# A change to a kernel

A Trainium2 kernel in Tile for eight cores. Each change is traced through the code before it is run; then its result is given, and at the end why.

## The inputs

From the reference program:

~~~python
D_MODEL = 1024
BATCH = 1
SEQ = 2048
DEPTH = 1
GRID_W = 64
CTX_LEN = 256
N_HEADS = 8
HEAD_DIM = 64
D_ATTN = N_HEADS * HEAD_DIM
D_HYENA = 512
HYENA_ORDER = 2
FILTER_HIDDEN = 64
POS_BANDS = 16
POS_FEATS = 1 + 2 * POS_BANDS
DECAY_TARGET = 1e-2
DECAY_FAST_PCT = 0.3
DECAY_SLOW_PCT = 1.5
D_FF = 2816
CONV_WIDTH = 3
WIN_ROWS = 8
WIN_COLS = 16
ROPE_BASE = 10000.0
RMS_EPS = 1e-6
N_BRANCHES = 2
N_MOD = 6
D_IN = 3 * D_ATTN + (HYENA_ORDER + 1) * D_HYENA + N_BRANCHES * D_MODEL
kernel_name = 'hybrid_na_hyena_convffn_dit_block'
~~~

The reference program's inputs, by name, type and shape, before any split over the cores:

~~~text
x: bfloat16 [1, 2048, 1024]
c: bfloat16 [1, 1024]
ctx: bfloat16 [1, 256, 1024]
c_ctx: bfloat16 [1024]
w_mod: bfloat16 [1, 1024, 6144]
b_mod: bfloat16 [1, 6144]
norm_mix_pre: bfloat16 [1, 1024]
norm_mix_post: bfloat16 [1, 1024]
norm_ffn_pre: bfloat16 [1, 1024]
norm_ffn_post: bfloat16 [1, 1024]
w_in: bfloat16 [1, 1024, 5120]
b_in: bfloat16 [1, 5120]
na_rpb: bfloat16 [1, 8, 15, 31]
hy_conv_w: bfloat16 [1, 3, 1536]
hy_conv_b: bfloat16 [1, 1536]
hy_filt_w1: bfloat16 [1, 33, 64]
hy_filt_b1: bfloat16 [1, 64]
hy_filt_w2: bfloat16 [1, 64, 64]
hy_filt_b2: bfloat16 [1, 64]
hy_filt_w3: bfloat16 [1, 64, 1024]
hy_filt_b3: bfloat16 [1, 1024]
hy_sin_freq: bfloat16 [1, 2, 64]
hy_decay: bfloat16 [1, 2, 512]
hy_skip: bfloat16 [1, 512]
w_o_na: bfloat16 [1, 512, 1024]
w_o_hy: bfloat16 [1, 512, 1024]
w_out: bfloat16 [1, 1024, 1024]
ffn_w_up: bfloat16 [1, 1024, 5632]
ffn_conv_w: bfloat16 [1, 3, 5632]
ffn_conv_b: bfloat16 [1, 5632]
ffn_w_down: bfloat16 [1, 2816, 1024]
~~~

## The kernel

This version passes the check below.

~~~python
import math
import ml_dtypes
import numpy as np
import concourse.bass as bass
from concourse import mybir
BF = mybir.dt.bfloat16
F32 = mybir.dt.float32
AF = mybir.ActivationFunctionType
ALU = mybir.AluOpType
AX = mybir.AxisListType
NPBF = ml_dtypes.bfloat16
RG = [list(range(8))]
AXES = ("core_a", "core_b", "hbm")
NEG = -1.0e30
T = 256
W = 290
D = 1024
KD = 8
EPS = 1e-6
DBG = None
def input_shard_spec():
    return {
        "ctx": (None, AXES, None),
        "na_rpb": (None, AXES, None, None),
    }
_CONST_LAYOUT = {}
def _consts():
    two_pi = 2.0 * math.pi
    parts = {}
    parts["ident"] = np.eye(128)
    parts["ones"] = np.ones((128, 128))
    sq, pq, sk, pk = (np.zeros((128, 128)) for _ in range(4))
    for i in range(64):
        sq[i, i] = 1.0
        sk[64 + i, i] = 1.0
        if i % 32 < 16:
            pq[i + 16, i] = -1.0
            pk[64 + i + 16, i] = -1.0
        else:
            pq[i - 16, i] = 1.0
            pk[64 + i - 16, i] = 1.0
    for m in (sq, pq, sk, pk):
        m[:, 64:] = m[:, :64]
    parts["sq"], parts["pq"], parts["sk"], parts["pk"] = sq, pq, sk, pk
    k1 = np.arange(17)
    def stage1(n1s):
        ang = two_pi * np.outer(n1s, k1) / 32.0
        return np.stack([np.sin(ang), np.cos(ang), -np.sin(ang)], axis=1)
    f = stage1(np.arange(16))
    s1z = np.zeros((8, 16, 3, 17, 8))
    for c in range(8):
        s1z[c, :, :, :, c] = f
    parts["s1z"] = s1z.reshape(128, 408)
    f = stage1(np.arange(32)).reshape(2, 16, 3, 17)
    s1k = np.zeros((2, 4, 16, 3, 17, 4))
    for c in range(4):
        s1k[:, c, :, :, :, c] = f
    parts["s1k"] = s1k.reshape(128, 204)
    n1 = np.arange(16)
    e4 = np.zeros((32, 4, 4, 16))
    for j in range(32):
        if j <= 16:
            v = np.cos(two_pi * n1 * j / 32.0) * (1.0 if j in (0, 16) else 2.0)
        else:
            v = -2.0 * np.sin(two_pi * n1 * (j - 16) / 32.0)
        for c in range(4):
            e4[j, c, c, :] = v / 4096.0
    parts["e4"] = e4.reshape(128, 64)
    flip = np.zeros((128, 128))
    for p in range(64):
        flip[p, 63 - p] = 1.0
        flip[p, 64 + 63 - p] = 1.0
    parts["flip"] = flip
    qc = np.arange(64)[:, None]
    kc = np.arange(64)[None, :]
    cs = np.clip(qc - 8, 0, 48)
    m = np.where((kc >= cs) & (kc < cs + 16), 0.0, NEG)
    parts["colmask"] = np.concatenate([m, m], axis=0)
    off = 0
    _CONST_LAYOUT.clear()
    for name, a in parts.items():
        _CONST_LAYOUT[name] = (off, off + a.shape[1])
        off += a.shape[1]
    cb = np.concatenate(list(parts.values()), axis=1).astype(NPBF)
    n2 = np.arange(128)
    k2 = np.arange(128)
    th = two_pi * ((n2[:, None, None] * (k1[None, :, None] + 32 * k2[None, None, :])) % 4096) / 4096.0
    fwd = np.stack([np.cos(th), -np.sin(th)], axis=2).astype(NPBF)
    tht = np.transpose(th, (2, 1, 0))
    inv = np.stack([np.cos(tht), np.sin(tht)], axis=2).astype(NPBF)
    pos = np.arange(2048)
    row = (pos // 64).astype(np.float64)
    col = (pos % 64).astype(np.float64)
    invf = 10000.0 ** (-np.arange(16) / 16.0)
    ang = np.zeros((64, 2048))
    for i in range(64):
        ang[i] = (row if i < 32 else col) * invf[i % 16]
    rope = np.stack([np.cos(ang), np.sin(ang)], axis=1)
    rope = np.concatenate([rope, rope], axis=0).astype(NPBF)
    def feats(p):
        p = p.astype(np.float32)
        t = p / np.float32(2047)
        bands = np.linspace(1e-4, 15, 16).astype(np.float32)
        a = np.float32(2.0 * math.pi / 2048) * p[:, None] * bands[None, :]
        a = a.astype(np.float64)
        return np.concatenate([t[:, None], np.cos(a), -np.sin(a)], axis=1).T
    zf = np.concatenate(
        [feats(pos), feats((2048 - pos) % 2048), np.ones((1, 2048))], axis=0
    ).astype(np.float32)
    edge = np.ones((8, 2), np.float32)
    edge[0, 0] = 0.0
    edge[7, 1] = 0.0
    colf = np.zeros((128, 4), np.float32)
    colf[:, 0] = 1.0
    colf[:64, 0] = 0.125
    colf[:, 1] = np.where(np.arange(128) < 64, -1.0 / 2047, 1.0 / 2047)
    colf[:, 2] = np.where(np.arange(128) < 64, 0.0, -2048.0 / 2047)
    colf[:, 3] = EPS
    pair = np.zeros((128, 128), np.float32)
    for i in range(128):
        pair[i, i % 64] = 1.0
        pair[i, 64 + i % 64] = 1.0
    return dict(cb=cb, fwd=fwd, inv=inv, rope=rope, zf=zf, edge=edge, colf=colf, pair=pair)
def kernel(tc, ins, outs):
    nc = tc.nc
    C = _consts()
    dram = {k: nc.inline_tensor(v, name="cst_" + k) for k, v in C.items()}
    L = dict(_CONST_LAYOUT)
    out = outs[0]
    cst = tc.alloc_tile_pool(name="cst", bufs=1)
    w8p = tc.alloc_tile_pool(name="w8", bufs=4)
    act = tc.alloc_tile_pool(name="act", bufs=1)
    ps = tc.alloc_tile_pool(name="ps", bufs=1, space=bass.MemoryType.PSUM)
    drp = tc.alloc_tile_pool(name="drp", bufs=1, space=bass.MemoryType.DRAM)
    def mm_ps(name, dtype=F32, shape=None):
        return ps.tile(shape or [128, 512], dtype, name=name, tag="mm", bufs=4)
    def big_ps(name):
        return ps.tile([128, 1024], F32, name=name, tag="big", bufs=2)
    def dbg(name, t):
        if DBG is not None:
            DBG(tc, name, t)
    V, S, G, PE = nc.vector, nc.scalar, nc.gpsimd, nc.tensor
    order_ = tc.manual_schedule(engines={
        mybir.EngineType.SP, mybir.EngineType.Pool, mybir.EngineType.PE, mybir.EngineType.DVE, mybir.EngineType.Activation,
    })
    order_.__enter__()
    mall = act.tile([128, 8, 4], F32, name="mall")
    mallB = act.tile([128, 8, 4], F32, name="mallB")
    rAt, rBt, rCt = (act.tile([128, 8, T], BF, name="r" + n, tag="r" + n) for n in "ABC")
    rA, rB, rC = rAt[:], rBt[0:64], rCt[:]
    rV = act.tile([128, 8, 2, 64], BF, name="rV")
    rX = act.tile([64, 8, 32], BF, name="rX")
    rU = drp.tile([32, 8, 64], BF, name="rU")
    YR = act.tile([128, 8, 258], BF, name="YR")
    mid = tc.collective(
        replica_groups=RG, sems=9,
        shared_outs=[mall[:], mallB[:], rA, rB, rC, rV[:], rX[:], rU[:], YR[:]],
    )
    cc = mid.__enter__()
    semi = iter(cc.sems)
    def exchange(dst, src, **pattern):
        sem = next(semi)
        inc = cc.remote_dma_broadcast_einops(dst, src, remote_sem=sem, **pattern)
        cc.wait_inc(sem, inc, acquire=[dst])
    def a2a(dst, src):
        exchange(dst, src, rearrange="R p S f -> S p R f")
    RA_ = cst.tile([16, 128], BF, name="RA_")
    RB_ = cst.tile([120, 128], BF, name="RB_")
    def K(name, p0=0, p1=128):
        a, b = L[name]
        return cbt[p0:p1, a:b]
    ncb = C["cb"].shape[1]
    cbt = cst.tile([128, ncb], BF, name="cbt")
    rows = lambda src: src.rearrange("(a b) -> a b", b=128)
    x = ins["x"]
    xt = act.tile([128, 2, D], BF, name="xt", tag="a1")
    xh = act.tile([34, D], BF, name="xh", tag="xh")
    nc.scalar.dma_start(out=RA_[0:8], in_=rows(ins["c"][0, :]))
    nc.scalar.dma_start(out=RA_[8:16], in_=rows(ins["c_ctx"][:]))
    nc.scalar.dma_start(out=cbt[:, 0:256], in_=dram["cb"][:, 0:256])
    nc.scalar.dma_start(out=xh[1:33, :], in_=ins["ctx"][0])
    colf = cst.tile([128, 4], F32, name="colf")
    nc.scalar.dma_start(out=colf[:], in_=dram["colf"][:])
    pid = nc.sync.partition_id()
    nc.sync.dma_start(out=xt[:], in_=x[0, bass.ds(pid * T, T), :].rearrange("(a p) d -> p a d", p=128))
    wmv = ins["w_mod"][0].rearrange("(k p) n -> p k n", p=128)
    wma = act.tile([128, 8, 256], BF, name="wma", tag="FA")
    nc.sync.dma_start(out=xh[0:1, :], in_=x[0, bass.ds((pid * T + T) % 2048, 1), :])
    nc.sync.dma_start(out=xh[33:34, :], in_=x[0, bass.ds((pid * T + 2047) % 2048, 1), :])
    nc.sync.dma_start(out=wma[:], in_=wmv[:, :, bass.ds(pid * 256, 256)])
    zft = act.tile([67, 2048], F32, name="zft", tag="f8a")
    zf = zft[:]
    nc.sync.dma_start(out=zf, in_=dram["zf"][:])
    nc.sync.dma_start(out=RB_[72:120], in_=rows(ins["b_mod"][0, :]))
    for i, nm in enumerate(("norm_mix_pre", "norm_mix_post", "norm_ffn_pre", "norm_ffn_post")):
        nc.sync.dma_start(out=RB_[40 + 8 * i : 48 + 8 * i], in_=rows(ins[nm][0, :]))
    nc.sync.dma_start(out=RB_[0:40], in_=rows(ins["b_in"][0]))
    ident = K("ident")
    ones = K("ones")
    epsc = colf[:, 3:4]
    w1s = cst.tile([67, 128], BF, name="w1s")
    w2s = cst.tile([128, 128], BF, name="w2s")
    w3s = cst.tile([128, 128], BF, name="w3s")
    sfb = cst.tile([128, 2, 2, 64], BF, name="sfb")
    RC_ = cst.tile([16, 128], BF, name="RC_")
    RD_ = cst.tile([8, 128], BF, name="RD_")
    rp = cst.tile([15, 128], BF, name="rp")
    for t in (w1s, w2s, w3s, RC_, RD_, rp):
        V.memset(t[:], 0.0)
    two = lambda row: row.rearrange("o (e d) -> o e d", e=1)
    halves = lambda row: row.rearrange("o (e d) -> o e d", e=2)
    for l in range(2):
        nc.gpsimd.dma_start(out=sfb[:, l], in_=two(ins["hy_sin_freq"][0, l : l + 1, :]).broadcast_to([128, 2, 64]))
    for d in range(2):
        c0 = 64 * d
        nc.gpsimd.dma_start(out=w1s[33 * d : 33 * d + 33, c0 : c0 + 64], in_=ins["hy_filt_w1"][0])
    nc.gpsimd.dma_start(out=halves(w1s[66:67, :]), in_=two(ins["hy_filt_b1"][0:1, :]).broadcast_to([1, 2, 64]))
    nc.gpsimd.dma_start(out=rp[:, 48:79], in_=ins["na_rpb"][0, 0])
    iot = act.tile([128, 512], F32, name="iot", tag="zr")
    G.iota(iot[:], pattern=[[1, 512]], base=0, channel_multiplier=0, allow_small_or_imprecise_dtypes=True)
    gp = nc.gpsimd.partition_id()
    for d in range(2):
        c0 = 64 * d
        nc.gpsimd.dma_start(out=w2s[c0 : c0 + 64, c0 : c0 + 64], in_=ins["hy_filt_w2"][0])
        nc.gpsimd.dma_start(out=w3s[c0 : c0 + 64, c0 : c0 + 64], in_=ins["hy_filt_w3"][0, :, bass.ds(gp * 64 + 512 * d, 64)])
    nc.gpsimd.dma_start(out=halves(RC_[11:12, :]), in_=two(ins["hy_filt_b2"][0:1, :]).broadcast_to([1, 2, 64]))
    nc.gpsimd.dma_start(out=halves(RC_[12:13, :]), in_=two(ins["hy_sin_freq"][0, 1:2, :]).broadcast_to([1, 2, 64]))
    nc.gpsimd.dma_start(out=halves(RC_[8:9, :]), in_=halves(ins["hy_filt_b3"][0:1, :])[:, :, bass.ds(gp * 64, 64)])
    nc.gpsimd.dma_start(out=halves(RC_[9:10, :]), in_=ins["hy_decay"][0:1, :, bass.ds(gp * 64, 64)])
    nc.gpsimd.dma_start(out=RC_[10:11, 0:64], in_=ins["hy_skip"][0:1, bass.ds(gp * 64, 64)])
    S.preload_act_table_set("natural_log_exp_and_others")
    colA = cst.tile([128, 16], F32, name="colA")
    pt = mm_ps("pt", BF, [128, 1024])
    PE.transpose(pt[:, 0:16], RA_[:], ident[0:16, 0:16])
    V.tensor_copy(colA[:], pt[:, 0:16])
    sg = act.tile([128, 16], F32, name="sg")
    S.activation(sg[:], colA[:], AF.Exp, scale=-1.0)
    V.tensor_scalar(sg[:], sg[:], 1.0, None, ALU.add)
    V.reciprocal(sg[:], sg[:])
    ct = act.tile([128, 2, 8], BF, name="ct")
    V.tensor_tensor(ct[:].rearrange("p a b -> p (a b)"), sg[:], colA[:], ALU.mult)
    xT = act.tile([128, 8, W + 1], BF, name="xT")
    sqx = act.tile([128, 8, W], BF, name="sqx", tag="sq")
    pss = big_ps("pss")
    for k in range(8):
        p = mm_ps("px", BF, [128, 1024])
        for a in range(2):
            PE.transpose(p[:, 128 * a : 128 + 128 * a], xt[:, a, k * 128 : k * 128 + 128], ident)
        PE.transpose(p[:, 256:290], xh[:, k * 128 : k * 128 + 128], ident[0:34, 0:34])
        V.tensor_copy(xT[:, k, 1:291], p[:, 0:290])
        S.activation(sqx[:, k, :], xT[:, k, 1:291], AF.Square)
    pm = mm_ps("pm")
    for i in range(2):
        for k in range(8):
            PE.matmul(pm[:, 2 * i : 2 * i + 2], wma[:, k, i * 128 : i * 128 + 128], ct[:, :, k], start=(k == 0), stop=(k == 7))
    msend = act.tile([128, 4], F32, name="msend")
    V.tensor_copy(msend[:], pm[:, 0:4])
    exchange(mall[:], msend[:], repeat="R p f -> S p R f")
    for k in range(8):
        PE.matmul(pss[:, 0:W], ones, sqx[:, k, :], start=(k == 0), stop=(k == 7))
    w1f = act.tile([67, 128], F32, name="w1f")
    V.scalar_tensor_tensor(w1f[:], w1s[:], 1.0 / (2 * math.pi), sfb[0:67, 0].rearrange("p a b -> p (a b)"), ALU.mult, ALU.mult)
    V.tensor_copy(xT[:, :, 0], xT[:, :, 290])
    rst = act.tile([128, W], F32, name="rst")
    rsb = act.tile([128, W + 1], BF, name="rsb")
    S.activation(rst[:], pss[:, 0:W], AF.Ln, scale=1.0 / D, bias=epsc)
    S.activation(rsb[:, 1:291], rst[:], AF.Exp, scale=-0.5)
    V.tensor_copy(rsb[:, 0:1], rsb[:, 290:291])
    modA = act.tile([128, 16, 2], F32, name="modA")
    modB = act.tile([128, 32], F32, name="modB")
    rpd = drp.tile([15, 128], BF, name="rpd")
    nc.gpsimd.dma_start(out=rpd[:], in_=rp[:])
    cw, cbv = ins["hy_conv_w"], ins["hy_conv_b"]
    for r, lo, c0 in ((0, 1024, 0), (0, 0, 64), (4, 512, 0)):
        nc.gpsimd.dma_start(out=RD_[r : r + 3, c0 : c0 + 64], in_=cw[0, :, bass.ds(gp * 64 + lo, 64)])
        nc.gpsimd.dma_start(out=RD_[r + 3 : r + 4, c0 : c0 + 64], in_=cbv[0:1, bass.ds(gp * 64 + lo, 64)])
    toe = cst.tile([64, 15, 64], BF, name="toe")
    nc.gpsimd.dma_start(out=toe[:], in_=_rd(rpd, 0, [[1, 64], [128, 15], [1, 64]]))
    edge = cst.tile([128, 2], F32, name="edge")
    nc.gpsimd.dma_start(out=edge[:], in_=dram["edge"][bass.ds(gp, 1), :].broadcast_to([128, 2]))
    pair = cst.tile([128, 128], F32, name="pair")
    nc.sync.dma_start(out=pair[:], in_=dram["pair"][:])
    vbias = cst.tile([128, 512], BF, name="vbias")
    nc.sync.dma_start(out=vbias[:], in_=ins["b_in"][0:1, 1024:1536].broadcast_to([128, 512]))
    R2 = cst.tile([128, 128], BF, name="R2")
    R3 = cst.tile([48, 128], BF, name="R3")
    fcw = ins["ffn_conv_w"][0].rearrange("t (a b) -> (t a) b", b=128)
    nc.sync.dma_start(out=R2[:], in_=fcw[0:128])
    nc.sync.dma_start(out=R3[0:4], in_=fcw[128:132])
    nc.sync.dma_start(out=R3[4:48], in_=ins["ffn_conv_b"][0].rearrange("(a b) -> a b", b=128))
    gate = drp.tile([128, 4], F32, name="gate")
    nc.sync.dma_start(out=gate[:], in_=msend[:])
    wi = ins["w_in"][0].rearrange("(k p) n -> p k n", p=128)
    wp = {}
    def load_w(nm, o, parts=1, tag="w8"):
        t = w8p.tile([128, 8, 512], BF, name="w" + nm, tag=tag, bufs=2 if tag == "wx" else None)
        n = 512 // parts
        for h in range(parts):
            nc.sync.dma_start(out=t[:, :, n * h : n * h + n], in_=wi[:, :, 512 * o + n * h : 512 * o + n * h + n])
        wp[nm] = t
    load_w("vh", 5, 2)
    load_w("x0", 3, 2)
    load_w("x1", 4)
    nc.sync.dma_start(out=cbt[:, 256:ncb], in_=dram["cb"][:, 256:ncb])
    load_w("q", 0)
    load_w("k", 1, tag="wx")
    load_w("v", 2, tag="wx")
    ci = act.tile([128, 2, 17, 2, 128], BF, name="ci", tag="ci")
    fwd, inv = ci[:, 0], ci[:, 1]
    nc.sync.dma_start(out=fwd, in_=dram["fwd"][:])
    rope = act.tile([128, 2, 2048], BF, name="rope", tag="f8b")
    gates_n = [0]
    def after(ap):
        t = drp.tile(list(ap.shape), BF, name=f"after{gates_n[0]}")
        gates_n[0] += 1
        nc.sync.dma_start(out=t[:], in_=ap)
    h1t = act.tile([128, 2048], F32, name="h1t", tag="f8b")
    h1 = h1t[:]
    h2 = act.tile([128, 2048], BF, name="h2", tag="a9")
    MAGIC = 12582912.0
    SIN2PI = 6.2831
    b2c = act.tile([128, 3], F32, name="b2c")
    def mlp_post(layer, n, p):
        sl = slice(n * 512, n * 512 + 512)
        rn = act.tile([128, 512], F32, name="rn", tag="rr", bufs=2)
        if layer == 0:
            V.tensor_scalar(rn[:], p, MAGIC, None, ALU.add)
        else:
            V.tensor_scalar(rn[:], p, b2c[:, 0:1], MAGIC, ALU.add, ALU.add)
        V.scalar_tensor_tensor(rn[:], rn[:], MAGIC, p, ALU.subtract, ALU.subtract)
        bias = b2c[:, 1:2] if layer else 0.0
        S.activation((h1 if layer == 0 else h2)[:, sl], rn[:], AF.Sin, scale=-SIN2PI, bias=bias)
    cols = cst.tile([128, 120], F32, name="cols")
    pt = mm_ps("pt2", BF, [128, 1024])
    PE.transpose(pt[:, 0:120], RB_[:], ident[0:120, 0:120])
    V.tensor_copy(cols[:], pt[:, 0:120])
    hT = act.tile([128, 8, W], BF, name="hT", tag="hT")
    pl1 = []
    def l1p(n):
        return pl1[n // 2][:, 512 * (n % 2) : 512 * (n % 2) + 512]
    def l1_mm(n):
        if n % 2 == 0:
            pl1.append(big_ps("pf1"))
        PE.matmul(l1p(n), w1f[:], zf[:, n * 512 : n * 512 + 512], start=True, stop=True)
    for n in range(2):
        l1_mm(n)
    for k in range(8):
        V.tensor_tensor(hT[:, k, :], xT[:, k, 0:W], rsb[:, 0:W], ALU.mult)
    mall_v = mall[:].rearrange("p r (i j) -> p (r i) j", j=2)
    V.tensor_tensor(modA[:], mall_v, cols[:, 72:88].rearrange("p (i o) -> p i o", o=1).broadcast_to([128, 16, 2]), ALU.add)
    mc = act.tile([128, 7, 8], F32, name="mc")
    gpre = cols[:, 40:48]
    V.scalar_tensor_tensor(mc[:, 0], modA[:, 8:16, 0], 1.0, gpre, ALU.add, ALU.mult)
    V.scalar_tensor_tensor(mc[:, 1], modA[:, 8:16, 1], 1.0, gpre, ALU.add, ALU.mult)
    for k in range(8):
        V.tensor_scalar(hT[:, k, 0:258], hT[:, k, 0:258], mc[:, 0, k : k + 1], modA[:, k, 0:1], ALU.mult, ALU.add)
    for n in range(2):
        mlp_post(0, n, l1p(n))
    for k in range(8):
        S.activation(hT[:, k, 258:W], hT[:, k, 258:W], AF.Identity, scale=mc[:, 1, k : k + 1], bias=modA[:, k, 1:2])
    gbh = act.tile([128, 16], F32, name="gbh")
    V.tensor_scalar(gbh[:], cols[:, 24:40], 0.5, None, ALU.mult)
    qb = act.tile([128, 4], F32, name="qb")
    V.tensor_scalar(qb[:], cols[:, 0:4], 0.125, None, ALU.mult)
    dbg("hT", hT)
    sA = act.tile([128, 8, T], BF, name="sA", tag="sA")
    sB = act.tile([64, 8, T], BF, name="sB", tag="sB")
    sC = act.tile([128, 8, T], BF, name="sC", tag="sC")
    sV = act.tile([128, 8, 2, 64], BF, name="sV", tag="xh")
    sX = act.tile([64, 8, 32], BF, name="sX")
    sU = act.tile([32, 8, 64], BF, name="sU")
    def proj(nm, bc, buf, p0, c1, m):
        p = mm_ps("pj")
        for k in range(8):
            PE.matmul(p[:, 1:c1], wp[nm][:, k, m * 128 : m * 128 + 128], hT[:, k, 1:c1], start=(k == 0), stop=(k == 7))
        proj_post(nm, bc, buf, p0, m, p)
    def proj_post(nm, bc, buf, p0, m, p):
        for h in range(2):
            s = 2 * m + h
            pin = slice(64 * h, 64 * h + 64)
            bias = (qb if nm == "q" else cols)[pin, bc + m : bc + m + 1]
            sc = 0.125 if nm == "q" else 1.0
            pairs = [(buf[p0 : p0 + 64, s, :], p[pin, 1:257])]
            if nm == "k":
                pairs.append((sX[:, s, :], p[pin, 258:W]))
            for o_, i_ in pairs:
                if m % 2 == 0:
                    S.activation(o_, i_, AF.Identity, bias=bias, scale=sc)
                elif nm == "q":
                    V.tensor_scalar(o_, i_, sc, bias, ALU.mult, ALU.add)
                else:
                    V.tensor_scalar(o_, i_, bias, None, ALU.add)
    vps = [mm_ps("pj") for _ in range(4)]
    for k in range(8):
        for m in range(4):
            PE.matmul(vps[m][:, 1:257], wp["vh"][:, k, m * 128 : m * 128 + 128], hT[:, k, 1:257], start=(k == 0), stop=(k == 7))
    w2f = act.tile([128, 128], F32, name="w2f")
    for n in (2, 3):
        l1_mm(n)
    for m in range(4):
        proj_post("vh", 20, sC, 0, m, vps[m])
    for n in (2, 3):
        mlp_post(0, n, l1p(n))
    V.scalar_tensor_tensor(w2f[:], w2s[:], 1.0 / (2 * math.pi), sfb[:, 1].rearrange("p a b -> p (a b)"), ALU.mult, ALU.mult)
    colC = cst.tile([128, 16], F32, name="colC")
    pt = mm_ps("pt3", BF, [128, 1024])
    PE.transpose(pt[:, 0:16], RC_[:], ident[0:16, 0:16])
    V.tensor_copy(colC[:], pt[:, 0:16])
    V.scalar_tensor_tensor(b2c[:, 0:1], colC[:, 11:12], 1.0 / (2 * math.pi), colC[:, 12:13], ALU.mult, ALU.mult)
    V.tensor_scalar(b2c[:, 1:2], b2c[:, 0:1], SIN2PI, None, ALU.mult)
    def mlp(n):
        p = mm_ps("pf")
        PE.matmul(p[:], w2f[:], h1[:, n * 512 : n * 512 + 512], start=True, stop=True)
        mlp_post(1, n, p[:])
    for m in range(4):
        proj("x0", 12, sC, 64, 257, m)
        if m >= 2:
            mlp(m - 2)
    a2a(rC, sC[:])
    kk = act.tile([128, 2048], BF, name="kk", tag="cC")
    ksum = act.tile([128, 8], F32, name="ksum")
    def filt(n):
        sl = slice(n * 512, n * 512 + 512)
        ex = act.tile([128, 512], F32, name="ex", tag="rr", bufs=2)
        S.activation(ex[:], iot[:], AF.Exp, scale=dec[:, 1:2], bias=dec[:, 2 + n : 3 + n])
        p = mm_ps("pf3")
        PE.matmul(p[:], w3s[:], h2[:, sl], start=True, stop=True)
        V.scalar_tensor_tensor(kk[:, sl], p[:], colC[:, 8:9], ex[:], ALU.add, ALU.mult)
        if n == 0:
            V.memset(kk[64:128, 0:1], 0.0)
        ab = act.tile([128, 512], BF, name="ab", tag="t2", bufs=2)
        S.activation(ab[:], kk[:, sl], AF.Abs, accum_out=ksum[:, 2 + n : 3 + n])
    for m in range(4):
        proj("x1", 16, sB, 0, 257, m)
        if m == 0:
            after(sB[:, 0, 0:8])
            wmb = w8p.tile([128, 8, 512], BF, name="wmb", tag="w8")
            nc.sync.dma_start(out=wmb[:], in_=wmv[:, :, bass.ds(pid * 512 + 2048, 512)])
            nc.sync.dma_start(out=rope[:], in_=dram["rope"][:])
        if m < 2:
            mlp(m + 2)
    a2a(rB, sB[:])
    S.preload_act_table_set("exp_and_others")
    dec = act.tile([128, 8], F32, name="dec")
    S.activation(dec[:, 0:1], colC[:, 9:10], AF.Abs)
    V.tensor_tensor(dec[:, 1:2], dec[:, 0:1], colf[:, 1:2], ALU.mult)
    V.tensor_tensor(dec[:, 2:3], dec[:, 0:1], colf[:, 2:3], ALU.mult)
    for n in range(1, 4):
        V.scalar_tensor_tensor(dec[:, 2 + n : 3 + n], dec[:, 1:2], 512.0 * n, dec[:, 2:3], ALU.mult, ALU.add)
    for m in range(4):
        proj("q", 0, sA, 0, 257, m)
        if m == 0:
            after(sA[0:64, 0, 0:8])
            load_w("g0", 6)
            load_w("g1", 7)
        filt(m)
    kb = act.tile([128, 2048], BF, name="kb", tag="a3")
    kd = drp.tile([2, 64, 2048], BF, name="kd")
    kr = act.tile([128, 16, 128], BF, name="kr", tag="a4")
    bful = act.tile([128, 15, 64], BF, name="bful")
    bint = act.tile([128, 13, 64], BF, name="bint")
    bed = {i: act.tile([128, 12, 64], BF, name=f"bed{i}") for i in (0, 1, 14, 15)}
    def bias_full(a, b):
        p = mm_ps("pbz")
        n = (b - a) * 64
        PE.matmul(p[:, 0:n], K("flip", 0, 64), toe[:, a:b, :], start=True, stop=True)
        V.tensor_tensor(
            bful[:, a:b, :],
            p[:, 0:n].rearrange("p (j c) -> p j c", c=64),
            K("colmask").rearrange("p (o c) -> p o c", o=1).broadcast_to([128, b - a, 64]),
            ALU.add,
        )
    def bias_edge(i):
        for h in range(2):
            r = 2 * i + h
            o = 7 - r if i < 2 else 31 - r
            V.tensor_copy(bed[i][64 * h : 64 * h + 64, 0:8, :], bful[64 * h : 64 * h + 64, o : o + 8, :])
    for m in range(4):
        proj("k", 4, sA, 64, W, m)
        if m in (1, 2):
            bias_full(*((0, 8), (8, 15))[m - 1])
        elif m == 3:
            V.tensor_reduce(ksum[:, 0:1], ksum[:, 2:6], AX.X, ALU.add)
            pks = mm_ps("pks")
            PE.matmul(pks[:, 0:1], pair[:], ksum[:, 0:1], start=True, stop=True)
    a2a(rA, sA[:])
    a2a(rX[:], sX[:])
    V.reciprocal(ksum[:, 1:2], pks[:, 0:1])
    V.tensor_scalar(kb[:], kk[:], ksum[:, 1:2], None, ALU.mult)
    V.scalar_tensor_tensor(kb[0:64, 0:1], kk[0:64, 0:1], ksum[0:64, 1:2], colC[0:64, 10:11], ALU.mult, ALU.add)
    V.memset(bint[:, 0:9, :], NEG)
    V.memset(bint[:, 9:13, :], 0.0)
    V.tensor_copy(bint[0:64, 0:8, :], bful[0:64, 3:11, :])
    V.tensor_copy(bint[64:128, 1:9, :], bful[64:128, 3:11, :])
    for a, (c0, n) in enumerate(((258, 32), (1, 128), (129, 128))):
        p = mm_ps("pjv")
        for k in range(8):
            PE.matmul(p[0:n, :], hT[:, k, c0 : c0 + n], wp["v"][:, k, :], start=(k == 0), stop=(k == 7))
        dst_ = sV[:, :, a - 1, :] if a else sU[:]
        V.tensor_tensor(
            dst_, p[0:n, :].rearrange("p (s c) -> p s c", s=8),
            vbias[0:n, :].rearrange("p (s c) -> p s c", s=8), ALU.add,
        )
        if a == 0:
            a2a(rU[:], sU[:])
            after(sU[:, 0, 0:8])
            nc.sync.dma_start(out=inv, in_=dram["inv"][:])
    nc.gpsimd.dma_start(out=kd[:].rearrange("d c t -> (d c) t"), in_=kb[:])
    exchange(rV[:].rearrange("p r a c -> p r (a c)"), sV[:].rearrange("p r a c -> p r (a c)"), rearrange="R p S f -> S p R f")
    for d in range(2):
        nc.gpsimd.dma_start(out=kr[64 * d : 64 * d + 64], in_=_rd(kd, d * 64 * 2048, [[128, 64], [4 * 2048, 16], [1, 128]]))
    flat = {n: t.rearrange("p r t -> p (r t)") for n, t in (("A", rA), ("B", rB), ("C", rC))}
    vx = act.tile([128, 2, 64], BF, name="vx")
    for h in range(2):
        nc.sync.dma_start(out=vx[:, h, :], in_=_rd(rU, 256 * h, [[64, 4], [512, 32], [1, 64]]))
    load_w("g2", 8)
    load_w("g3", 9)
    w8v = lambda src: src.rearrange("(k p) n -> p k n", p=128)
    colD = cst.tile([128, 8], F32, name="colD")
    pt = mm_ps("pt5", BF, [128, 1024])
    PE.transpose(pt[:, 0:8], RD_[:], ident[0:8, 0:8])
    V.tensor_copy(colD[:], pt[:, 0:8])
    dg = act.tile([128, 6, 128], BF, name="dg")
    for j in range(6):
        c = j if j < 3 else 1 + j
        V.tensor_scalar(dg[:, j, :], ident, colD[:, c : c + 1], None, ALU.mult)
    cC = act.tile([128, 2048], BF, name="cCt", tag="cC")
    zz = act.tile([64, 2048], BF, name="zz", tag="sB")
    def conv(n):
        for nm, j0, pn in (("C", 0, 128), ("B", 3, 64)):
            p = mm_ps("pcv")
            u = flat[nm]
            t0 = n * 512
            PE.matmul(p[0:pn, :], dg[0:pn, j0 + 1, 0:pn], u[0:pn, t0 : t0 + 512], start=True, stop=False)
            a = 1 if n == 0 else 0
            PE.matmul(p[0:pn, a:512], dg[0:pn, j0, 0:pn], u[0:pn, t0 + a - 1 : t0 + 511], start=False, stop=False)
            b = 511 if n == 3 else 512
            PE.matmul(p[0:pn, 0:b], dg[0:pn, j0 + 2, 0:pn], u[0:pn, t0 + 1 : t0 + b + 1], start=False, stop=True)
            if nm == "C":
                S.activation(cC[:, t0 : t0 + 512], p[:], AF.Identity, bias=colD[:, 3:4])
            else:
                V.scalar_tensor_tensor(zz[:, t0 : t0 + 512], p[0:64, :], colD[0:64, 7:8], cC[0:64, t0 : t0 + 512], ALU.add, ALU.mult)
    for n in range(4):
        conv(n)
    zd = drp.tile([64, 2048], BF, name="zd")
    nc.gpsimd.dma_start(out=zd[:], in_=zz[:])
    zr = act.tile([128, 8, 128], BF, name="zr", tag="zr")
    nc.gpsimd.dma_start(out=zr[:], in_=_rd(zd, 0, [[128, 128], [8 * 2048, 8], [1, 128]]))
    dbg("zz", zz)
    def stage2(src, mats, k0, n, name):
        p = mm_ps(name)
        pv = p[:].rearrange("p (k s c) -> p k s c", k=4, s=2)
        for k in range(n):
            PE.matmul(pv[:, k], mats[:, k0 + k, 0, :], src[:, 1:3, k0 + k, :], start=True, stop=False)
            PE.matmul(pv[:, k], mats[:, k0 + k, 1, :], src[:, 0:2, k0 + k, :], start=False, stop=True)
        return pv
    HA = act.tile([128, 3, 17, 64], BF, name="HA", tag="FA")
    for g in range(0, 16, 2):
        p = mm_ps("pk1")
        for e in range(2):
            PE.matmul(p[:, 204 * e : 204 * e + 204], kr[:, g + e, :], K("s1k"), start=True, stop=True)
        dst_ = HA[:].rearrange("p a b c -> p (a b) c")[:, :, g * 4 : g * 4 + 8].rearrange("p m (e c) -> p e m c", e=2)
        src_ = p[:, 0:408].rearrange("p (e a c) -> p e a c", e=2, c=4)
        if g % 4 == 0:
            S.activation(dst_, src_, AF.Copy)
        else:
            V.tensor_copy(dst_, src_)
    Hs = act.tile([128, 17, 2, 64], BF, name="Hs")
    for k0 in range(0, 17, 4):
        n = min(4, 17 - k0)
        pv = stage2(HA, fwd, k0, n, "pk2")
        if k0 % 8 == 0:
            S.activation(Hs[:, k0 : k0 + n], pv[:, 0:n], AF.Copy)
        else:
            V.tensor_copy(Hs[:, k0 : k0 + n], pv[:, 0:n])
    dbg("Hs", Hs)
    pm = mm_ps("pmb")
    for i in range(4):
        for k in range(8):
            PE.matmul(pm[:, i : i + 1], wmb[:, k, i * 128 : i * 128 + 128], ct[:, 0:1, k], start=(k == 0), stop=(k == 7))
    msendB = act.tile([128, 4], F32, name="msendB")
    V.tensor_copy(msendB[:], pm[:, 0:4])
    exchange(mallB[:], msendB[:], repeat="R p f -> S p R f")
    qr = act.tile([128, 2048], BF, name="qr", tag="a1")
    kr_ = act.tile([128, 2048], BF, name="krt", tag="a3")
    kc = rX[:].rearrange("p r t -> p (r t)")
    def rotate(n):
        sl = slice(n * 512, n * 512 + 512)
        rt = act.tile([128, 2, 512], BF, name="rt", tag="rr", bufs=2)
        V.tensor_tensor(rt[:, 0, :], flat["A"][:, sl], rope[:, 0, sl], ALU.mult)
        V.tensor_tensor(rt[:, 1, :], flat["A"][:, sl], rope[:, 1, sl], ALU.mult)
        for sel, per, dst_ in (("sq", "pq", qr), ("sk", "pk", kr_)):
            p = mm_ps("prt")
            PE.matmul(p[:], K(sel), rt[:, 0, :], start=True, stop=False)
            PE.matmul(p[:], K(per), rt[:, 1, :], start=False, stop=True)
            S.activation(dst_[:, sl], p[:], AF.Copy)
    gt = act.tile([128, 16, 258], BF, name="gt", tag="f8a")
    def gates(j):
        p = mm_ps("pg")
        for k in range(8):
            PE.matmul(p[:, 0:258], wp[f"g{j // 4}"][:, k, (j % 4) * 128 : (j % 4) * 128 + 128], hT[:, k, 0:258], start=(k == 0), stop=(k == 7))
        S.activation(gt[:, j, :], p[:, 0:258], AF.Tanh, scale=0.5, bias=gbh[:, j : j + 1])
        V.tensor_scalar(gt[:, j, :], gt[:, j, :], 0.5, 0.5, ALU.mult, ALU.add)
    gates(0)
    rotate(0)
    for i in (0, 1, 14, 15):
        V.memset(bed[i][:, 8:12, :], 0.0)
        bias_edge(i)
    wov = []
    g2 = drp.tile([128, 8], BF, name="gate2")
    nc.sync.dma_start(out=g2[:], in_=kr_[:, 0:8])
    for h in range(2):
        t = w8p.tile([128, 4, D], BF, name="wov", tag="wx", bufs=2)
        for i, nm in enumerate(("w_o_na", "w_o_hy")):
            nc.sync.dma_start(out=t[64 * i : 64 * i + 64], in_=ins[nm][0].rearrange("(r p) n -> p r n", p=64)[:, 4 * h : 4 * h + 4, :])
        wov.append(t)
    wout = []
    for h in range(2):
        t = w8p.tile([128, 8, 512], BF, name="wout", tag="w8")
        nc.sync.dma_start(out=t[:], in_=w8v(ins["w_out"][0])[:, :, 512 * h : 512 * h + 512])
        wout.append(t)
    vs = rV[:].rearrange("p r a c -> p (r a) c")
    YS = act.tile([128, 8, 258], BF, name="YS", tag="sq")
    V.memset(YS[:, 0, 0:1], 0.0)
    V.memset(YS[:, 7, 257:258], 0.0)
    st_ = {}
    def geom(i):
        inter = 2 <= i <= 13
        k0 = 128 * (i - 2) if inter else (0 if i < 2 else 1536)
        return inter, k0, 576 if inter else 512
    def scores(i):
        inter, k0, nn = geom(i)
        tot = nn + 256
        bt = (bint if inter else bed[i])[:].rearrange("p a b -> p (a b)")
        sp = big_ps("sp")
        q = slice(i * 128, i * 128 + 128)
        PE.matmul(sp[:, 0:512], qr[64:128, q], kr_[64:128, k0 : k0 + 512], start=True, stop=True)
        if inter:
            PE.matmul(sp[:, 512:576], qr[0:64, q], kr_[0:64, k0 + 512 : k0 + 576], start=True, stop=True)
        PE.matmul(sp[:, nn:tot], flat["A"][0:64, q], kc, start=True, stop=True)
        mx = act.tile([128, 4], F32, name="mx", bufs=3)
        pr = act.tile([128, 832], BF, name="pr", bufs=3)
        V.tensor_tensor_reduce(sp[:, 0:tot], sp[:, 0:tot], bt[:, 0:tot], 1.0, -3.0e38, ALU.add, ALU.max, mx[:, 3:4])
        V.tensor_scalar(mx[:, 0:1], mx[:, 3:4], -1.0, None, ALU.mult)
        st_[i] = (sp, mx, pr, tot)
    def soft(i):
        sp, mx, pr, tot = st_[i]
        S.activation(pr[:, 0:tot], sp[:, 0:tot], AF.Exp, bias=mx[:, 0:1], accum_out=mx[:, 1:2])
    def norm(i):
        sp, mx, pr, tot = st_[i]
        V.reciprocal(mx[:, 2:3], mx[:, 1:2])
        V.tensor_scalar(pr[:, 0:tot], pr[:, 0:tot], mx[:, 2:3], None, ALU.mult)
    def chunks_of(i):
        inter, k0, nn = geom(i)
        c = [(c * 128, k0 // 128 + c, 128) for c in range(4)] + [(nn, 16, 128), (nn + 128, 17, 128)]
        return c + ([(512, k0 // 128 + 4, 64)] if inter else [])
    def transp(i):
        pr = st_[i][2]
        pp = mm_ps("pp", BF, [128, 1024])
        for c, (o, _, w) in enumerate(chunks_of(i)):
            PE.transpose(pp[0:w, c * 128 : c * 128 + 128], pr[:, o : o + w], ident)
        pT = act.tile([128, 7, 128], BF, name="pT", bufs=2)
        cp = V.tensor_copy if i % 2 == 0 else (lambda o_, i_: S.activation(o_, i_, AF.Copy))
        cp(pT[:, 0:6, :], pp[:, 0:768].rearrange("p (c q) -> p c q", c=6))
        if geom(i)[0]:
            cp(pT[0:64, 6, :], pp[0:64, 768:896])
        st_[i] = pT
    def values(i):
        pT = st_.pop(i)
        po = mm_ps("po")
        ch = chunks_of(i)
        for c, (o, vt, w) in enumerate(ch):
            PE.matmul(po[0:64, 0:128], (vs[0:w, vt, :] if vt < 16 else vx[0:w, vt - 16, :]), pT[0:w, c, :], start=(c == 0), stop=(c == len(ch) - 1))
        o = 1 + (i % 2) * 128
        S.activation(YS[0:64, i // 2, o : o + 128], po[0:64, 0:128], AF.Copy)
    ZA = act.tile([128, 3, 17, 64], BF, name="ZA", tag="FA")
    def z1(g):
        p = mm_ps("pz1")
        PE.matmul(p[:, 0:408], zr[:, g, :], K("s1z"), start=True, stop=True)
        S.activation(
            ZA[:].rearrange("p a b c -> p (a b) c")[:, :, g * 8 : g * 8 + 8],
            p[:, 0:408].rearrange("p (a c) -> p a c", c=8),
            AF.Copy,
        )
    YA = act.tile([128, 3, 17, 64], BF, name="YA", tag="f8b")
    def z2(k0):
        n = min(4, 17 - k0)
        pv = stage2(ZA, fwd, k0, n, "pz2")
        zs = act.tile([128, 4, 2, 64], BF, name="zs", tag="t1", bufs=3)
        S.activation(zs[:, 0:n], pv[:, 0:n], AF.Copy)
        t1 = act.tile([128, 4, 2, 64], BF, name="tz1", tag="t2", bufs=2)
        t2 = act.tile([128, 4, 2, 64], BF, name="t2", bufs=2)
        hr = Hs[:, k0 : k0 + n, 0:1, :].broadcast_to([128, n, 2, 64])
        hi = Hs[:, k0 : k0 + n, 1:2, :].broadcast_to([128, n, 2, 64])
        G.tensor_tensor(t1[:, 0:n], zs[:, 0:n], hr, ALU.mult)
        G.tensor_tensor(t2[:, 0:n], zs[:, 0:n], hi, ALU.mult)
        G.tensor_tensor(YA[:, 1, k0 : k0 + n, :], t1[:, 0:n, 0, :], t2[:, 0:n, 1, :], ALU.subtract)
        G.tensor_tensor(YA[:, 2, k0 : k0 + n, :], t1[:, 0:n, 1, :], t2[:, 0:n, 0, :], ALU.add)
        G.tensor_scalar(YA[:, 0, k0 : k0 + n, :], YA[:, 2, k0 : k0 + n, :], -1.0, None, ALU.mult)
    Bs = act.tile([128, 16, 32, 4], BF, name="Bs", tag="sA")
    Bv = Bs[:].rearrange("p g j c -> p j g c")
    def z3(k0):
        n = min(4, 17 - k0)
        pv = stage2(YA, inv, k0, n, "pz3")
        S.activation(Bv[:, k0 : k0 + n], pv[:, 0:n, 0, :].rearrange("p k (g c) -> p k g c", c=4), AF.Copy)
        a = 1 if k0 == 0 else 0
        if k0 < 16:
            V.tensor_copy(Bv[:, 16 + k0 + a : 16 + k0 + n], pv[:, a:n, 1, :].rearrange("p k (g c) -> p k g c", c=4))
    BT = act.tile([128, 16, 128], BF, name="BT", tag="a4")
    def z4(h):
        p = mm_ps("pbt", BF, [128, 1024])
        for g in range(8):
            gg = 8 * h + g
            PE.transpose(p[:, g * 128 : g * 128 + 128], Bs[:, gg].rearrange("p j c -> p (j c)"), ident)
        V.tensor_copy(BT[:, 8 * h : 8 * h + 8, :], p[:].rearrange("p (g m) -> p g m", g=8))
    y4 = act.tile([64, 16, 128], BF, name="y4", tag="sB")
    yd = drp.tile([64, 2048], BF, name="yd")
    yc = act.tile([128, 2048], BF, name="yc", tag="sC")
    def z5(q):
        p = mm_ps("py4")
        PE.matmul(p[0:64, :], K("e4"), BT[:, q * 4 : q * 4 + 4, :], start=True, stop=True)
        S.activation(y4[:, q * 4 : q * 4 + 4, :], p[0:64, :].rearrange("p (g m) -> p g m", g=4), AF.Copy)
    def z6():
        nc.sync.dma_start(out=_rd(yd, 0, [[128, 64], [4 * 2048, 16], [1, 128]]), in_=y4[:])
        nc.sync.dma_start(out=yc[64:128, :], in_=yd[:])
    def z7():
        V.tensor_tensor(
            YS[64:128, :, 1:257],
            yc[64:128, :].rearrange("p (s t) -> p s t", s=8),
            cC[64:128, :].rearrange("p (s t) -> p s t", s=8),
            ALU.mult,
        )
    def mods():
        V.tensor_tensor(modB[:], mallB[:].rearrange("p r i -> p (r i)"), cols[:, 88:120], ALU.add)
        V.tensor_tensor(mc[:, 2], modB[:, 0:8], cols[:, 48:56], ALU.mult)
        V.scalar_tensor_tensor(mc[:, 3], modB[:, 16:24], 1.0, cols[:, 56:64], ALU.add, ALU.mult)
        V.tensor_tensor(mc[:, 4], modB[:, 24:32], cols[:, 64:72], ALU.mult)
    def seq(*fs):
        return lambda: [f() for f in fs]
    B = lambda f, *a: (lambda: f(*a))
    nop = lambda: None
    fill = [
        seq(B(rotate, 1), B(z1, 0)),
        seq(*[B(z1, g) for g in range(1, 6)]),
        seq(B(z1, 6), B(z1, 7), B(rotate, 2)),
        seq(B(z2, 0), B(rotate, 3)),
        seq(B(z2, 4), B(gates, 1)),
        seq(B(z2, 8), B(gates, 2)),
        seq(B(z2, 12), B(gates, 3)),
        seq(B(z2, 16), B(gates, 4)),
        seq(B(gates, 5), B(z3, 0)),
        seq(B(z3, 4), B(gates, 6)),
        seq(B(z3, 8), B(gates, 7)),
        seq(B(z3, 12), B(z3, 16), B(gates, 8)),
        seq(B(z4, 0), B(z4, 1), B(gates, 9)),
        seq(*[B(z5, q) for q in range(4)], z6, mods),
        seq(B(gates, 10)),
        seq(B(gates, 11)),
        nop,
        z7,
    ]
    for i in range(18):
        if i < 16:
            scores(i)
        if i >= 2:
            transp(i - 2)
        if 1 <= i < 17:
            norm(i - 1)
        if i < 16:
            soft(i)
        fill[i]()
        if i >= 2:
            values(i - 2)
    V.tensor_copy(YS[:, 1:8, 0], YS[:, 0:7, 256])
    V.tensor_copy(YS[:, 0:7, 257], YS[:, 1:8, 1])
    a2a(YR[:], YS[:])
    mid.__exit__(None, None, None)
    dbg("YR", YR)
    for j in range(12, 16):
        gates(j)
    GR = act.tile([128, D], BF, name="GR", tag="zr")
    mcb = act.tile([128, 8], BF, name="mcb")
    V.tensor_copy(mcb[:], mc[:, 4])
    for h in range(2):
        p = mm_ps("pgr")
        for k in range(4):
            PE.matmul(p[:, k * 128 : k * 128 + 128], mcb[:, 4 * h + k : 4 * h + k + 1].broadcast_to([128, 128]), ident, start=True, stop=True)
        V.tensor_copy(GR[:, 512 * h : 512 * h + 512], p[:])
    fcol = act.tile([128, 176], F32, name="fcol")
    p = mm_ps("pfc", BF, [128, 1024])
    PE.transpose(p[:, 0:128], R2[:], ident)
    PE.transpose(p[:, 128:176], R3[:], ident[0:48, 0:48])
    V.tensor_copy(fcol[:], p[:, 0:176])
    wuv = ins["ffn_w_up"][0].rearrange("(k p) n -> p k n", p=128)
    wdv = ins["ffn_w_down"][0].rearrange("(k p) n -> p k n", p=128)
    def load_up(c):
        wu = w8p.tile([128, 8, 2, 256], BF, name="wu", tag="wx" if c in (2, 3, 8, 9) else "w8", bufs=2 if c in (2, 3, 8, 9) else None)
        nc.sync.dma_start(out=wu[:, :, 0, :], in_=wuv[:, :, 256 * c : 256 * c + 256])
        nc.sync.dma_start(out=wu[:, :, 1, :], in_=wuv[:, :, 2816 + 256 * c : 2816 + 256 * c + 256])
        return wu
    wd = [None] * 22
    def load_dn(j0, n, pool, tag):
        t = pool.tile([128, n, 1024], BF, name="wd", tag=tag)
        nc.sync.dma_start(out=t[:], in_=wdv[:, j0 : j0 + n, :])
        for j in range(n):
            wd[j0 + j] = t[:, j, :]
    NH = 258
    mT = act.tile([128, 8, NH], BF, name="mT", tag="a9")
    pacc = [big_ps("pacc") for _ in range(2)]
    S.preload_act_table_set("natural_log_exp_and_others")
    def merge_k(k):
        pa, pb = mm_ps("pa"), mm_ps("pb")
        for r in range(8):
            PE.matmul(pa[:, 0:NH], wov[r // 4][0:64, r % 4, k * 128 : k * 128 + 128], YR[0:64, r, :], start=(r == 0), stop=(r == 7))
            PE.matmul(pb[:, 0:NH], wov[r // 4][64:128, r % 4, k * 128 : k * 128 + 128], YR[64:128, r, :], start=(r == 0), stop=(r == 7))
        m1 = act.tile([128, 2, NH], BF, name="m1", tag="t2", bufs=2)
        V.tensor_tensor(m1[:, 0, :], pa[:, 0:NH], gt[:, k, :], ALU.mult)
        V.tensor_tensor(m1[:, 1, :], pb[:, 0:NH], gt[:, 8 + k, :], ALU.mult)
        V.tensor_tensor(mT[:, k, :], m1[:, 0, :], m1[:, 1, :], ALU.add)
    def wout_mm(p, j, k):
        PE.matmul(p, wout[j // 4][:, k, (j % 4) * 128 : (j % 4) * 128 + 128], mT[:, k, :], start=(k == 0), stop=(k == 7))
    accj = [pacc[j // 2][:, 512 * (j % 2) : 512 * (j % 2) + NH] for j in range(4)]
    for k in range(8):
        merge_k(k)
        if k >= 2:
            for j in range(4):
                wout_mm(accj[j], j, k - 2)
    for k in (6, 7):
        for j in range(4):
            wout_mm(accj[j], j, k)
    sq = act.tile([128, 8, W], BF, name="sq2", tag="sq")
    oT = act.tile([128, 8, NH], BF, name="oT", tag="a3")
    pss = mm_ps("pss2")
    def post_j(j, p):
        S.activation(sq[:, j, 0:NH], p, AF.Square)
        V.tensor_scalar(oT[:, j, :], p, mc[:, 2, j : j + 1], None, ALU.mult)
    def ss_j(j):
        PE.matmul(pss[:, 0:NH], ones, sq[:, j, 0:NH], start=(j == 0), stop=(j == 7))
    for j in range(4):
        post_j(j, accj[j])
    for j in range(4, 8):
        p = mm_ps("po2")
        for k in range(8):
            wout_mm(p[:, 0:NH], j, k)
        post_j(j, p[:, 0:NH])
        ss_j(j - 4)
    for j in range(4, 8):
        ss_j(j)
    def rstd(pss_, n):
        a = act.tile([128, W], F32, name="rst2", tag="rst")
        b = act.tile([128, W], BF, name="rsb2", tag="rsb")
        S.activation(a[:, 0:n], pss_[:, 0:n], AF.Ln, scale=1.0 / D, bias=epsc)
        S.activation(b[:, 0:n], a[:, 0:n], AF.Exp, scale=-0.5)
        return b
    rb = rstd(pss, NH)
    x2 = act.tile([128, 8, NH], BF, name="x2", tag="sC")
    sq = act.tile([128, 8, W], BF, name="sq3", tag="sq")
    pss = mm_ps("pss3")
    for k in range(8):
        E = G if k in (3, 7) else V
        E.tensor_tensor(oT[:, k, :], oT[:, k, :], rb[:, 0:NH], ALU.mult)
        E.tensor_tensor(x2[:, k, :], oT[:, k, :], xT[:, k, 0:NH], ALU.add)
        S.activation(sq[:, k, 0:NH], x2[:, k, :], AF.Square)
    order = (0, 1, 2, 4, 5, 3, 6, 7)
    for n, k in enumerate(order):
        PE.matmul(pss[:, 0:NH], ones, sq[:, k, 0:NH], start=(n == 0), stop=(n == 7))
    dbg("x2", x2)
    rb = rstd(pss, NH)
    h2T = act.tile([128, 8, NH], BF, name="h2T", tag="hT")
    for k in range(8):
        V.tensor_tensor(h2T[:, k, :], x2[:, k, :], rb[:, 0:NH], ALU.mult)
        V.tensor_scalar(h2T[:, k, :], h2T[:, k, :], mc[:, 3, k : k + 1], modB[:, 8 + k : 9 + k], ALU.mult, ALU.add)
        for c, e in ((0, 0), (257, 1)):
            V.tensor_scalar(h2T[:, k, c : c + 1], h2T[:, k, c : c + 1], edge[:, e : e + 1], None, ALU.mult)
    ggs = [act.tile([128, 8, T], BF, name="gg", tag="r" + n) for n in "BCA"]
    gg = lambda j: ggs[j // 8][:, j % 8, :]
    def up_post(ps2, jt):
        res = []
        for v in range(2):
            col = jt + 22 * v
            p = ps2[v]
            u1 = act.tile([128, T], F32, name="u1", tag="t1", bufs=3)
            S.activation(u1[:], p[:, 1:257], AF.Identity, scale=fcol[:, 44 + col : 45 + col], bias=fcol[:, 132 + col : 133 + col])
            V.scalar_tensor_tensor(u1[:], p[:, 0:256], fcol[:, col : col + 1], u1[:], ALU.mult, ALU.add)
            u2 = act.tile([128, T], BF, name="u2", bufs=3)
            V.scalar_tensor_tensor(u2[:], p[:, 2:258], fcol[:, 88 + col : 89 + col], u1[:], ALU.mult, ALU.add)
            res.append(u2)
        ga = act.tile([128, T], BF, name="ga", bufs=2)
        S.activation(ga[:], res[0][:], AF.Gelu_apprx_tanh)
        V.tensor_tensor(gg(jt), ga[:], res[1][:], ALU.mult)
    x2t = act.tile([128, 2, D], BF, name="x2t", tag="cC")
    for c in range(11):
        wu = load_up(c)
        if c == 1:
            load_dn(0, 8, act, "ci")
        elif c == 3:
            load_dn(8, 4, act, "f8b")
        elif c == 5:
            load_dn(12, 4, act, "f8a")
        elif c == 7:
            load_dn(16, 3, act, "FA")
        elif c == 8:
            load_dn(19, 2, act, "sA")
            load_dn(21, 1, act, "a9")
        if c == 0:
            tiles = [mm_ps("pu") for _ in range(4)]
            for k in range(8):
                for n, t in enumerate(tiles):
                    h, v = n // 2, n % 2
                    PE.matmul(t[:, 0:NH], wu[:, k, v, h * 128 : h * 128 + 128], h2T[:, k, :], start=(k == 0), stop=(k == 7))
            up_post(tiles[0:2], 0)
            up_post(tiles[2:4], 1)
            for a in range(2):
                p = big_ps("px2")[:].bitcast(BF) if False else ps.tile([128, 2048], BF, name="px2", tag="big", bufs=2)
                for k in range(8):
                    PE.transpose(p[:, k * 128 : k * 128 + 128], x2[:, k, 1 + 128 * a : 129 + 128 * a], ident)
                V.tensor_copy(x2t[:, a, :], p[:, 0:1024])
            continue
        for h in range(2):
            jt = 2 * c + h
            tiles = []
            for v in range(2):
                p = mm_ps("pu")
                for k in range(8):
                    PE.matmul(p[:, 0:NH], wu[:, k, v, h * 128 : h * 128 + 128], h2T[:, k, :], start=(k == 0), stop=(k == 7))
                tiles.append(p)
            up_post(tiles, jt)
    pieces = [(0, 0, 512), (0, 512, 512), (1, 0, 256), (1, 256, 256), (1, 512, 256), (1, 768, 256)]
    allo = [w8p.tile([128, 8, 512], BF, name="allo", tag="w8") for _ in range(4)]
    recv = []
    for n, (a, c0, w) in enumerate(pieces):
        if a == 0:
            recv.append(allo[n][:])
        else:
            o = allo[2 + (n - 2) // 2][:].rearrange("p r f -> p (r f)")
            h = (n - 2) % 2
            recv.append(o[:, 2048 * h : 2048 * h + 2048].rearrange("p (r f) -> p r f", r=8))
    S.preload_act_table_set("natural_log_exp_and_others")
    ovs = act.tile([128, 2, D], BF, name="ovs", tag="sB")
    with tc.collective(replica_groups=RG, sems=6, shared_outs=[t[:] for t in allo]) as cc2:
        for a in range(2):
            acc = big_ps(f"acc{a}")
            st = act.tile([128, 6], F32, name="st", bufs=2)
            t0 = act.tile([128, D], BF, name="t0", tag="a4")
            jk = act.tile([128, 512], BF, name="jk", tag="xh")
            for n in range(2):
                sl = slice(n * 512, n * 512 + 512)
                for jt in range(22):
                    PE.matmul(acc[:, sl], gg(jt)[:, a * 128 : a * 128 + 128], wd[jt][:, sl], start=(jt == 0), stop=(jt == 21))
                S.activation(jk[:], acc[:, sl], AF.Square, accum_out=st[:, n : n + 1])
                V.tensor_tensor(t0[:, sl], acc[:, sl], GR[:, sl], ALU.mult)
            V.tensor_tensor(st[:, 2:3], st[:, 0:1], st[:, 1:2], ALU.add)
            S.activation(st[:, 3:4], st[:, 2:3], AF.Ln, scale=1.0 / D, bias=epsc)
            S.activation(st[:, 4:5], st[:, 3:4], AF.Exp, scale=-0.5)
            ov = ovs[:, a]
            for n, (pa_, c0, w) in enumerate(pieces):
                if pa_ != a:
                    continue
                sl = slice(c0, c0 + w)
                S.activation(t0[:, sl], t0[:, sl], AF.Copy, scale=st[:, 4:5])
                V.tensor_tensor(ov[:, sl], t0[:, sl], x2t[:, a, sl], ALU.add)
                inc = cc2.remote_dma_broadcast_einops(recv[n], ov[:, sl], remote_sem=cc2.sems[n], repeat="R p f -> S p R f")
                cc2.wait_inc(cc2.sems[n], inc, acquire=[recv[n]])
                nc.sync.dma_start(out=out[0].rearrange("(r a p) d -> a p r d", r=8, a=2)[a][:, :, sl], in_=recv[n])
    order_.__exit__(None, None, None)
    for pool in (drp, ps, act, w8p, cst):
        pool.release()
def _rd(t, off, ap):
    a = t[:]
    return bass.AP(tensor=a.tensor, offset=a.offset + off, ap=ap)
~~~

## The check

Each version is built for the chip and then run in the instruction-level simulator with its race detector on. The run must end, and the outputs must be finite and agree with the reference within bounds. A version can fail by a data race, a semaphore race, a deadlock, NaN or inf, wrong values, a read of memory that it has not written, or a refusal by the build. The simulator fills memory that was never written with NaN and refuses most reads of bytes that still belong to an earlier tile. Tile gives a tile its slot at its first write; tiles of one tag take their slots in the order in which the code first writes them, while other ready work may be reordered; a deadlock over slots is found when the kernel is built.

## Change 1, to the kernel above

~~~diff
--- before.py
+++ after.py
@@ -3,6 +3,7 @@
 import numpy as np
 import concourse.bass as bass
 from concourse import mybir
+from concourse.libnrt import PhysicalAddress, get_dma_mask_from_physical, logical_to_physical_core_id
 BF = mybir.dt.bfloat16
 F32 = mybir.dt.float32
 AF = mybir.ActivationFunctionType
@@ -937,7 +938,7 @@
             recv.append(o[:, 2048 * h : 2048 * h + 2048].rearrange("p (r f) -> p r f", r=8))
     S.preload_act_table_set("natural_log_exp_and_others")
     ovs = act.tile([128, 2, D], BF, name="ovs", tag="sB")
-    with tc.collective(replica_groups=RG, sems=6, shared_outs=[t[:] for t in allo]) as cc2:
+    with tc.collective(replica_groups=RG, sems=len(pieces), shared_outs=[t[:] for t in allo]) as cc2:
         for a in range(2):
             acc = big_ps(f"acc{a}")
             st = act.tile([128, 6], F32, name="st", bufs=2)
@@ -959,9 +960,22 @@
                 sl = slice(c0, c0 + w)
                 S.activation(t0[:, sl], t0[:, sl], AF.Copy, scale=st[:, 4:5])
                 V.tensor_tensor(ov[:, sl], t0[:, sl], x2t[:, a, sl], ALU.add)
-                inc = cc2.remote_dma_broadcast_einops(recv[n], ov[:, sl], remote_sem=cc2.sems[n], repeat="R p f -> S p R f")
-                cc2.wait_inc(cc2.sems[n], inc, acquire=[recv[n]])
-                nc.sync.dma_start(out=out[0].rearrange("(r a p) d -> a p r d", r=8, a=2)[a][:, :, sl], in_=recv[n])
+        for arm in tc.SwitchCoreId([mybir.EngineType.Pool, mybir.EngineType.SP]):
+            rank = arm.logical % 8
+            first = logical_to_physical_core_id(arm.logical - rank, arm.node_id_4)
+            to = PhysicalAddress.from_phys(first, node_id=arm.node_id_4)
+            for n, (a, c0, w) in enumerate(pieces):
+                cc2.remote_dma(
+                    recv[n][:, rank, :], ovs[:, a, c0 : c0 + w], remote_sem=cc2.sems[n],
+                    pid=to.pnc, routing_id=to.rid,
+                    dma_engine_mask=get_dma_mask_from_physical(int(arm) % 128, first),
+                )
+            if rank == 0:
+                senders = [logical_to_physical_core_id(arm.logical + i, arm.node_id_4) for i in range(8)]
+                inc = sum(get_dma_mask_from_physical(i, first).bit_count() for i in senders)
+                for n, (a, c0, w) in enumerate(pieces):
+                    cc2.wait_inc(cc2.sems[n], inc, acquire=[recv[n]])
+                    nc.sync.dma_start(out=out[0].rearrange("(r a p) d -> a p r d", r=8, a=2)[a][:, :, c0 : c0 + w], in_=recv[n])
     order_.__exit__(None, None, None)
     for pool in (drp, ps, act, w8p, cst):
         pool.release()
~~~

### Trace

1. Hunks in order.
   - Import: adds `PhysicalAddress`, `get_dma_mask_from_physical`, `logical_to_physical_core_id`.
   - `sems=6` becomes `sems=len(pieces)`.
   - The per-piece broadcast, `wait_inc` and store to `out` leave the `a` loop.
   - After the loop, `tc.SwitchCoreId([Pool, SP])` runs one arm per core. Each arm makes six `remote_dma` sends from `ovs` into `recv[n][:, rank, :]`, and only the arm with `rank == 0` has six waits and six stores. Buffers: `ovs`, `allo` (tag `w8`), `cc2.sems[0..5]`, `out`. No PSUM bank or pool tag changes.

2. Semaphore count. `pieces` has six tuples: two for a=0 of width 512, four for a=1 of width 256. `len(pieces)` is 6, the old constant. Each semaphore is waited on at most once, before and after. The count is unchanged.

3. Shapes. For n=0, `recv[0]` is `allo[0][:]`, [128, 8, 512], so `recv[0][:, rank, :]` is [128, 512]; the source `ovs[:, 0, 0:512]` is [128, 512], bf16. For n=3, `o = allo[2]` flattened to 4096, h=1, columns 2048:4096 viewed as [128, 8, 256]; the slice is [128, 256] and the source `ovs[:, 1, 256:512]` matches. For n=5, allo index 2 + 3//2 = 3, h=1, columns 2048:4096, source `ovs[:, 1, 768:1024]`. All six match in shape and dtype and stay in bounds.

4. Do two senders write the same bytes on the target? Sender rank r writes row r of the 8-row dimension: at n=0, elements 512r to 512r+511 of each partition. Ranks 0, 3 and 7 cover 0-511, 1536-2047 and 3584-4095. For w=256, rank 7 covers 1792-2047 of its half. The rows are disjoint and together fill `recv[n]`, so the rank-0 store has no unwritten byte in its source.

5. Layout of the result. The store view is `out[0].rearrange("(r a p) d -> a p r d", r=8, a=2)[a][:, :, c0:c0+w]`, row r·256 + a·128 + p. Rank r loaded `x[0, pid*T ...]` as `(a p)`, and `x2t[:, a]` keeps that division. Row r of `recv` therefore belongs to output block r, provided `arm.logical % 8` is the same number as `partition_id`; the old einops form put rank R at index R in the same way. The function that numbers an arm is not printed.

6. Is `ovs` whole before it is sent? `V.tensor_tensor(ov[:, sl], t0[:, sl], x2t[:, a, sl], ALU.add)` remains for all six pieces, and `ov = ovs[:, a]`. The sends now follow both passes of the loop in program order, and Tile tracks the read after write on that tile. `ovs` has two separate planes, so a=1 does not overwrite a=0. `t0`, tag `a4`, is a single slot rotated as before, and its readers come before the switch. Nothing later writes `ovs`. This closes on Tile's dependency tracking.

7. Removed waits. The lost lines are six `cc2.wait_inc(... acquire=[recv[n]])` on every core; rank 0 keeps them in its arm. On ranks 1 to 7 no line reads `recv`, and no remote write arrives there because all `pid=to.pnc` point at `first`, the physical core of `arm.logical - rank`. So those cores need no arrival wait.

8. Can a fast sender overwrite `w8` bytes that rank 0 still uses as up weights? The `allo` tiles reuse the slots of `wu`, whose last readers are the `pu` matmuls. The region is still declared by `shared_outs=[t[:] for t in allo]` on the enclosing `tc.collective`, on every core, and the sends are still methods of `cc2` within it. The ready handshake belongs to that collective; its body is not printed, so the exact wait placed before `remote_dma` cannot be read here. No printed line takes the target outside the declared region.

9. Increment value. The sender passes `dma_engine_mask=get_dma_mask_from_physical(int(arm) % 128, first)`. The receiver sums `bit_count()` of the same function over eight senders. The Trainium skill's DMA page says a completion is counted by one strongly ordered +1 per participating SDMA engine and that only the full total means all data landed. One +1 per mask bit would make the sum exactly the full total; a smaller wait would be unsafe. Whether `remote_dma` adds exactly one per mask bit is decided in its unprinted body. The sender's `int(arm) % 128` and the receiver's `logical_to_physical_core_id(arm.logical + i, ...)` must name the same physical core; for rank 0, i runs 0 to 7 and i=0 is the self-send, which the old broadcast also had.

10. Can different increments meet one wait? `sems[n]` receives only piece n from eight senders and is waited on for all of them. Piece 0 from sender 3 cannot stand in for piece 1. No semaphore is shared by two pieces, and each is waited on for the total of its eight senders, so the partial-count hazard of two transfers on one semaphore does not arise.

11. Deadlock? Every arm issues all six sends before any wait. Rank 0's own sends precede its waits, and ranks 1 to 7 have no `wait_inc` inside the arm. There is no cycle among the printed waits. Switch arms cover Pool and SP, the engines for sends and stores; a scheduled block holds them as one unit, which here at most delays the sends.

12. Coverage of `out`. Before, each of eight cores stored all six pieces, a full copy per core. Now ranks 1 to 7 have no store to `out` at all. Would the check read those copies? If it reads each core's own `out`, unwritten memory shows as NaN on seven cores. If it takes the replicated result from the first core, rank 0 holds all 2048 rows. The lines that collect outputs are not printed, and `input_shard_spec` speaks only of inputs. This remains the largest open risk.

13. Neighbours on the queues. The rank-0 stores to `out` touch disjoint column ranges per a: 0-511 and 512-1023 for a=0, and four quarters for a=1, so no two overlap. Each reads `recv[n]` after its own acquire.

14. Weighing. No certain fault follows from the printed lines: shapes, offsets, source readiness, semaphore separation and wait order all close. The riskiest access is the cross-core write into `recv[n][:, rank, :]`, covered on the receiving side by `cc2.wait_inc(cc2.sems[n], inc, acquire=[recv[n]])` and on the release side by `shared_outs`. The main way to fail would be NaN from seven unwritten copies of `out`, next a mismatch of the hand-summed `inc`. The version is expected to pass, with a wide margin of doubt.

Verdict before the run: it passes the check (chance of passing: 56 in 100).

### Result

The version passed the check.

## Why change 1 passed

A near version read memory that it had not written, or went out of bounds:

~~~text
concourse.bass_interp.WorkerFailure: Worker process crashed during simulation: 2 (exit code 1), 3 (exit code 1), 4 (exit code 1), 5 (exit code 1), 7 (exit code 1)
Worker 2 raised RuntimeError: Attempt to read data for sbuf tensor allo_3010 (id: 345) accessed memory that's potentially conflicting with
- wu_2612 (line 798, id: 275)
(The other workers' errors are in this exception's `raised`, and on stderr.)
~~~

From that version to this one:

~~~diff
--- before.py
+++ after.py
@@ -961,5 +961,5 @@
                 S.activation(t0[:, sl], t0[:, sl], AF.Copy, scale=st[:, 4:5])
                 V.tensor_tensor(ov[:, sl], t0[:, sl], x2t[:, a, sl], ALU.add)
-        for arm in tc.SwitchCoreId([mybir.EngineType.Pool]):
+        for arm in tc.SwitchCoreId([mybir.EngineType.Pool, mybir.EngineType.SP]):
             rank = arm.logical % 8
             first = logical_to_physical_core_id(arm.logical - rank, arm.node_id_4)
@@ -974,8 +974,7 @@
                 senders = [logical_to_physical_core_id(arm.logical + i, arm.node_id_4) for i in range(8)]
                 inc = sum(get_dma_mask_from_physical(i, first).bit_count() for i in senders)
-                for n in range(len(pieces)):
+                for n, (a, c0, w) in enumerate(pieces):
                     cc2.wait_inc(cc2.sems[n], inc, acquire=[recv[n]])
-        for n, (a, c0, w) in enumerate(pieces):
-            nc.sync.dma_start(out=out[0].rearrange("(r a p) d -> a p r d", r=8, a=2)[a][:, :, c0 : c0 + w], in_=recv[n])
+                    nc.sync.dma_start(out=out[0].rearrange("(r a p) d -> a p r d", r=8, a=2)[a][:, :, c0 : c0 + w], in_=recv[n])
     order_.__exit__(None, None, None)
     for pool in (drp, ps, act, w8p, cst):
~~~

The change could most easily have broken at the stores to `out`. All six sends now target `first`, so the `allo` tiles are filled on rank 0 only. On ranks 1 to 7 no line, local or remote, writes them.

What keeps this right is that `nc.sync.dma_start(out=..., in_=recv[n])` stands inside `if rank == 0:`, directly after `cc2.wait_inc(cc2.sems[n], inc, acquire=[recv[n]])`, with SP added to the `SwitchCoreId` engines. `wait_inc` is only a declaration. Rank 0's store is the later reader of `recv[n]` in that arm, and so it waits for that arm's `inc`, the full total over eight senders.

The near version kept the stores after the join, so every core read `recv[n]`. Workers 2, 3, 4, 5 and 7 crashed. The one message printed, worker 2's, names `allo_3010` against `wu_2612`: the bytes there still belonged to an earlier tile of tag `w8`. No write had ever filled those bytes for `allo` there. The refusal rule comes from the message and the check's description. Moving the read under the rank test removes it.

The pass also shows that rank 0's copy of `out` was enough for this check.

The trace in hindsight. The forecast was right. Step 7 decided it: on ranks 1 to 7 "no line reads `recv`, and no remote write arrives there". That is the near version's fault, closed, although step 14 did not rank it as the riskiest place.

Step 11 is loose: "Every arm issues all six sends before any wait" treats `wait_inc` as executing. By default it holds no engine; the dependents are the six stores. Step 14's "cross-core write" was not where the near version broke; its fault was a local read on the other ranks.

The pass settles for the simulator the doubts of step 12 (seven cores without a store), step 9 (`inc` against the mask bits) and step 5 (arm numbering). Steps 8, 9 and 12 rested on unprinted bodies; none of this was run on a chip.

To carry over. When an all-core broadcast becomes a send to one rank, check that every read of the receive buffer sits under the same rank test as the wait, since on the other ranks the slot still holds an earlier tile's data.
